# A change to a kernel

A Trainium2 kernel in Tile. Each change is traced through the code before it is run; then its result is given, and at the end why.

## The inputs

From the reference program:

~~~python
D_MODEL = 1024
BATCH = 1
SEQ = 128
DEPTH = 1
DEC_BATCH = 1
DEC_SEQ = 1024
PAST_LEN = 128
GRID_W = 64
N_ATT_HEADS = 8
DIFF_HEAD_DIM = 64
V_HEAD_DIM = 2 * DIFF_HEAD_DIM
QK_WIDTH = N_ATT_HEADS * 2 * DIFF_HEAD_DIM
D_ATT = N_ATT_HEADS * V_HEAD_DIM
D_LRU = 1024
N_LRU_BLOCKS = 8
LRU_BLOCK = D_LRU // N_LRU_BLOCKS
CONV_WIDTH = 4
LRU_C = 8.0
D_MIX = D_ATT + D_LRU
SPLITS = (QK_WIDTH, 2 * QK_WIDTH, 2 * QK_WIDTH + D_ATT, 2 * QK_WIDTH + 2 * D_ATT, 2 * QK_WIDTH + 2 * D_ATT + D_LRU)
D_IN_TOTAL = 2 * QK_WIDTH + 2 * D_ATT + 2 * D_LRU
ROPE_BASE = 10000.0
Q_BLOCK = 128
EPS = 1e-6
kernel_name = "hybrid_diffattn_rglru_prefix_step"
_drawn_inputs = setup_inputs
def setup_inputs(seed: int = 0) -> dict:
    key = jax.random.key(seed)
    ks = jax.random.split(key, 32)
    f32 = jnp.float32
    nrm = lambda k, s, sc: jax.random.normal(k, s, f32) * sc
    a0 = jax.random.uniform(ks[20], (DEPTH, 2, D_LRU), f32, 0.9, 0.999)
    s0 = a0 ** (1.0 / LRU_C)
    return {
        "x_prompt": nrm(ks[0], (BATCH, SEQ, D_MODEL), 1.0),
        "x_sample": nrm(ks[1], (DEC_BATCH, DEC_SEQ, D_MODEL), 1.0),
        "cache_k": nrm(ks[2], (DEC_BATCH, DEPTH, PAST_LEN, N_ATT_HEADS, 2 * DIFF_HEAD_DIM), 1.0),
        "cache_v": nrm(ks[3], (DEC_BATCH, DEPTH, PAST_LEN, N_ATT_HEADS, V_HEAD_DIM), 1.0),
        "state_lru": nrm(ks[4], (DEC_BATCH, DEPTH, 2, D_LRU), 0.5),
        "c": nrm(ks[5], (DEC_BATCH, D_MODEL), 1.0),
        "c_ctx": nrm(ks[6], (D_MODEL,), 1.0),
        "w_ada": nrm(ks[7], (DEPTH, D_MODEL, 3 * D_MODEL), 0.5 * D_MODEL ** -0.5),
        "b_ada": nrm(ks[8], (DEPTH, 3 * D_MODEL), 0.02),
        "g_pre": 1.0 + nrm(ks[9], (DEPTH, D_MODEL), 0.02),
        "w_in": nrm(ks[10], (DEPTH, D_MODEL, D_IN_TOTAL), D_MODEL ** -0.5),
        "lambda_q1": nrm(ks[11], (DEPTH, DIFF_HEAD_DIM), 0.1),
        "lambda_k1": nrm(ks[12], (DEPTH, DIFF_HEAD_DIM), 0.1),
        "lambda_q2": nrm(ks[13], (DEPTH, DIFF_HEAD_DIM), 0.1),
        "lambda_k2": nrm(ks[14], (DEPTH, DIFF_HEAD_DIM), 0.1),
        "g_subln": 1.0 + nrm(ks[15], (DEPTH, V_HEAD_DIM), 0.02),
        "conv_w": nrm(ks[16], (DEPTH, CONV_WIDTH, D_LRU), CONV_WIDTH ** -0.5),
        "conv_b": nrm(ks[17], (DEPTH, D_LRU), 0.02),
        "w_rgate": nrm(ks[18], (DEPTH, 2, N_LRU_BLOCKS, LRU_BLOCK, LRU_BLOCK), LRU_BLOCK ** -0.5),
        "b_rgate": nrm(ks[19], (DEPTH, 2, D_LRU), 0.02),
        "w_igate": nrm(ks[21], (DEPTH, 2, N_LRU_BLOCKS, LRU_BLOCK, LRU_BLOCK), LRU_BLOCK ** -0.5),
        "b_igate": nrm(ks[22], (DEPTH, 2, D_LRU), 0.02),
        "lru_lambda": jnp.log(s0) - jnp.log1p(-s0),
        "w_out": nrm(ks[23], (DEPTH, D_MIX, D_MODEL), D_MIX ** -0.5),
        "g_post": 1.0 + nrm(ks[24], (DEPTH, D_MODEL), 0.02),
    }
def setup_inputs(seed=0):
    import zlib
    import numpy as np
    out = dict(_drawn_inputs(seed))
    spreads = {}
    factors = {'cache_k': 8.0,
     'cache_v': 8.0,
     'state_lru': 3.653,
     'g_pre': 2.991,
     'lambda_q1': 3.533,
     'lambda_k1': 8.0,
     'lambda_q2': 8.0,
     'lambda_k2': 8.0,
     'g_subln': 26.343,
     'b_rgate': 8.0,
     'b_igate': 7.495,
     'g_post': 22.65}
    for name, (base, spread) in spreads.items():
        noise = np.random.default_rng([zlib.crc32(name.encode()), seed]).standard_normal(out[name].shape)
        drawn = base * np.exp(spread * noise) if base else spread * noise
        out[name] = __import__('jax').numpy.asarray(drawn.astype(out[name].dtype))
    for name, factor in factors.items():
        out[name] = (out[name] * factor).astype(out[name].dtype)
    return out
~~~

## The kernel

This version passes the check below. Parts that the changes do not touch are left out, as marked.

~~~python
from contextlib import ExitStack
import numpy as np
import concourse.bass as bass
import concourse.tile as tile
from concourse import mybir
from concourse._compat import with_exitstack
from concourse.masks import make_identity
F32 = mybir.dt.float32
F32R = mybir.dt.float32r
F16 = mybir.dt.float16
I32 = mybir.dt.int32
AF = mybir.ActivationFunctionType
ALU = mybir.AluOpType
AX = mybir.AxisListType
PSUM = bass.MemoryType.PSUM
DRAM = bass.MemoryType.DRAM
P = 128
D = 1024
KT = D // P
NH = 8
HD = 64
CTX = 128
LAT = 1024
T = CTX + LAT
CH = 384
NCH = T // CH
KEYS = CTX + LAT
NT = T // P
UW = 1158
UC = UW // 3
ULAT = 130
EPS = 1e-6
SC = 32.0
# ... lines 34 to 40 stand in the diff
    for count, a, b in SPANS:
        done, phase = 0, 0
        for n in range(a, b + 1):
            left = count - done
            want = count * (n + 1 - a) / (b + 1 - a) - done
            first = 1 if phase == 3 else 0
            if phase == 0:
                second = 3
            elif phase == 3:
                second = 3 if want > 3.0 else 2
            else:
                second = 4 - phase
            second = left - first if n == b else min(second, left - first)
            out[n] = (first, second)
            done += first + second
            phase = (phase + first + second) % 4
        assert done == count, (count, done)
    return out
GRANULES = _granules()
LAG = 4
VSC = 2.0 ** 14
VEC_LAYOUT = [
    ("b_ada", 24), ("g_pre", 8), ("conv_w", 32), ("conv_b", 8), ("b_rgate", 16),
    ("b_igate", 16), ("lru_lambda", 16), ("state_lru", 16), ("g_subln", 1), ("cond", 16),
]
VEC_OFF = {}
_o = 0
for _n, _w in VEC_LAYOUT:
    VEC_OFF[_n] = (_o, _o + _w)
    _o += _w
NVEC = _o
@with_exitstack
def hybrid_step_kernel(ctx: ExitStack, tc: tile.TileContext, io):
    nc = tc.nc
    V, S, G, PE = nc.vector, nc.scalar, nc.gpsimd, nc.tensor
    const = ctx.enter_context(tc.tile_pool(name="const", bufs=1))
    dr = ctx.enter_context(tc.tile_pool(name="dr", bufs=1, space=DRAM))
    def f(ap):
        return ap.bitcast(F32)
    def move(out, in_):
        nc.sync.dma_start(out=f(out), in_=f(in_))
    def split_lo(eng, lo, val, hi):
        eng.tensor_tensor(out=lo, in0=val, in1=f(hi), op=ALU.subtract)
# ... lines 84 to 87 left out
    qs = [dr.tile([P, 3, T], F32R, name=f"qs{h}") for h in range(NH)]
    ks = dr.tile([P, 2, NH, T + CTX], F32R, name="ks")
    vs = [dr.tile([P, 2, 2, 10, P], F16, name=f"vs{i}") for i in range(NH // 2)]
    sgs = [dr.tile([P, T], F32, name=f"sgs{h}") for h in range(NH)]
    mixg = [dr.tile([P, len(g), 2, T], F32R, name=f"mix{i}") for i, g in enumerate(GROUPS)]
    mix = {kt: mixg[i][:, j] for i, g in enumerate(GROUPS) for j, kt in enumerate(g)}
# ... lines 94 to 103 left out
    G.memset(onesf, 1.0)
    G.memset(epsc, EPS)
    make_identity(nc, ident)
    epsh = const.tile([P, NH], F32, name="epsh")
# ... lines 108 to 121 left out
            V.tensor_scalar(out=yi, in0=x.bitcast(I32), scalar1=1, scalar2=None, op0=ALU.logical_shift_right)
        elif k == 2:
            V.tensor_scalar(out=yi, in0=yi, scalar1=-1, scalar2=0x5F3759DF, op0=ALU.mult, op1=ALU.add)
        elif k == 3:
            V.tensor_scalar(out=x, in0=x, scalar1=-0.5, scalar2=None, op0=ALU.mult)
        elif k % 3 == 1:
            V.tensor_tensor(out=t, in0=y, in1=y, op=ALU.mult)
        elif k % 3 == 2:
            V.tensor_tensor(out=t, in0=t, in1=x, op=ALU.mult)
        else:
            V.scalar_tensor_tensor(out=y, in0=t, scalar=1.5, in1=y, op0=ALU.add, op1=ALU.mult)
    NEWTON = range(1, 13)
    tiles = [(h, i) for h in range(NH - 1) for i in range(NT)] + [(NH - 1, i) for i in (3, 4, 5, 6, 7, 8, 1, 2, 0)]
    NTL = len(tiles)
    kts, vts, qts, ots, kqs, st = {}, {}, {}, {}, {}, {}
    wo_raws = {}
    def load_wo(kt, half):
        wo_raws[kt, half] = kp.tile([P, 512], F32, tag="wor", name=f"wor{kt}_{half}", bufs=4)
        nc.sync.dma_start(out=wo_raws[kt, half], in_=io["w_out"][kt * P:(kt + 1) * P, half * 512:(half + 1) * 512])
    wos = {}
    def split_wo(kt, half, eng=G):
        wh = kp.tile([P, 512], F32R, tag="woh", name=f"woh{kt}_{half}", bufs=8)
        wl = kp.tile([P, 512], F32R, tag="wol", name=f"wol{kt}_{half}", bufs=8)
        S.copy(out=wh, in_=wo_raws[kt, half])
        split_lo(eng, wl, wo_raws[kt, half], wh)
        wos[kt, half] = (wh, wl)
    def load_k(h, mp):
        if mp == 0:
            kts[h] = kp.tile([P, 2, T + CTX], F32R, tag="kt", name=f"kt{h}")
        move(out=kts[h][:, mp], in_=ks[:, mp, h])
    def load_v(h):
        vts[h] = kp.tile([P, 2, 10, P], F16, tag="vt", name=f"vt{h}")
# ... lines 154 to 160 stand in the diff
        def big(name):
            return psa.tile([P, 3, 512], F32, tag="big", name=name)
        def small(name):
            return psa.tile([P, 512], F32, tag="small", name=name, bufs=5)
        hp = pa.enter_context(tc.tile_pool(name="hp", bufs=1))
        hTh = [hp.tile([P, T], F32R, name=f"hTh{k}") for k in range(KT)]
        hTl = [hp.tile([P, T], F32R, name=f"hTl{k}") for k in range(KT)]
        wp = pa.enter_context(tc.tile_pool(name="wp", bufs=2))
        order = []
        for pr in range(4):
            for m in range(2):
                order += [(16 + pr, m), (20 + pr, m)]
        for pr in range(4):
            order += [(b + pr, m) for b in (0, 4, 8) for m in range(2)]
        for pr in range(4):
            order += [(12 + pr, m) for m in range(2)]
        raws, wts = {}, {}
        cnt = {"load": 0, "split": 0, "tick": 0}
        def w_load():
            i = cnt["load"]
            if i < len(order):
                pair, m = order[i]
                raws[i] = wp.tile([P, KT, P], F32, tag="wraw", name=f"wraw{i}", bufs=3)
                nc.sync.dma_start(out=raws[i], in_=io["w_in"][2 * pair + m])
                cnt["load"] += 1
        def w_split():
            i = cnt["split"]
            if i < len(order):
                pair, m = order[i]
                if m == 0:
                    wts[pair] = tuple(wp.tile([P, 2, KT, P], F32R, tag=t, name=f"{t}{pair}") for t in ("whi", "wlo"))
                hi, lo = wts[pair]
                S.copy(out=hi[:, m], in_=raws[i])
                split_lo(G, lo[:, m], raws[i], hi[:, m])
# ... lines 195 to 197 left out
        def after(d, fn):
            later.setdefault(cnt["tick"] + d, []).append(fn)
        def tick():
            cnt["tick"] += 1
            for fn in later.pop(cnt["tick"], []):
                fn()
        def chunk(acc, pair, m, j, k0=0, k1=KT):
            hi, lo = wts[pair]
            c = slice(j * CH, (j + 1) * CH)
            for k in range(k0, k1):
                mm3(acc[:, :CH], hi[:, m, k], lo[:, m, k], hTh[k][:, c], hTl[k][:, c], k == 0, k == KT - 1)
        with ExitStack() as stp:
            sp = stp.enter_context(tc.tile_pool(name="sp", bufs=1))
            sw = stp.enter_context(tc.tile_pool(name="sw", bufs=2))
# ... lines 212 to 221 left out
            xt = [sp.tile([P, T], F32, name=f"xt{k}") for k in range(KT)]
# ... lines 223 to 245 left out
            qsum = sp.tile([P, T], F32, name="qsum")
            xc = sp.tile([P, NT], F32, name="xc0")
            yc = sp.tile([P, NT], F32, name="yc0")
            tcol = sp.tile([P, NT], F32, name="tc0")
# ... lines 250 to 271 left out
            def normed(k):
                V.tensor_tensor(out=xt[k].rearrange("p (j c) -> p j c", j=3), in0=xt[k].rearrange("p (j c) -> p j c", j=3),
                                in1=rb[:, :, :CH], op=ALU.mult)
            def modulate(k, eng=V):
                for w, a, b in ((1, 0, CTX), (0, CTX, T)):
                    if eng is V:
                        V.tensor_scalar(out=xt[k][:, a:b], in0=xt[k][:, a:b], scalar1=sc1[:, w, k:k + 1],
                                        scalar2=sh1[:, w, k:k + 1], op0=ALU.mult, op1=ALU.add)
                    else:
                        S.activation(out=xt[k][:, a:b], in_=xt[k][:, a:b], func=AF.Identity, scale=sc1[:, w, k:k + 1],
                                     bias=sh1[:, w, k:k + 1])
                S.copy(out=hTh[k], in_=xt[k])
            def h_lo(k):
                split_lo(V if k in (0, 3, 4, 6, 7) else G, hTl[k], xt[k], hTh[k])
            def sqsum(k):
                sq = qsum if k == 0 else sw.tile([P, T], F32, tag="sq", name=f"sq{k}", bufs=2)
                S.activation(out=sq, in_=xt[k], func=AF.Square)
                if k:
                    V.tensor_tensor(out=qsum, in0=qsum, in1=sq, op=ALU.add)
# ... lines 291 to 297 left out
            for t in range(NT):
                PE.matmul(ssq[:, t:t + 1], lhsT=qsum[:, t * P:(t + 1) * P], rhs=onesf[:, 0:1], start=True, stop=True)
            V.tensor_scalar(out=xc, in0=ssq[:, :NT], scalar1=1.0 / D, scalar2=EPS, op0=ALU.mult, op1=ALU.add)
            for k in NEWTON:
# ... lines 302 to 305 left out
            for t in range(NT):
# ... lines 307 to 388 left out
        for t_ in xp:
            G.memset(t_[:, 0:1], 0.0)
            G.memset(t_[:, 129:131], 0.0)
            G.memset(t_[:, 1155:UW + 3], 0.0)
        def x_evac(n, j, acc):
            x_ = xp[n % 2]
            if j == 0:
                S.copy(out=x_[:, 1:1 + CTX], in_=acc[:, :CTX])
                S.copy(out=x_[:, 131:131 + CH - CTX], in_=acc[:, CTX:CH])
            else:
                S.copy(out=x_[:, 131 + j * CH - CTX:131 + (j + 1) * CH - CTX], in_=acc[:, :CH])
# ... lines 400 to 423 left out
        def split_u(n):
            b = blk[n]
            b["ul"] = lp.tile([P, UW], F32R, tag="ul", name=f"ul{n}", bufs=1)
            split_lo(G, b["ul"], b["u"], b["uh"])
        def gate(n, d, kind):
            b = blk[n]
            gwh, gwl = b["gw"]
            ga = big(f"ga{n}_{d}_{kind}")
            for j in range(3):
                c = slice(j * UC, (j + 1) * UC)
                mm3(ga[:, j, :UC], gwh[:, kind + d], gwl[:, kind + d], b["uh"][:, c], b["ul"][:, c], True, True)
            b0 = VEC_OFF["b_igate" if kind else "b_rgate"][0] + 8 * d + n
            gs = lp.tile([P, UW], F32, tag=f"gs{kind}", name=f"gs{n}_{d}_{kind}")
            S.activation(out=gs.rearrange("p (j c) -> p j c", j=3), in_=ga[:, :, :UC], func=AF.Sigmoid,
                         bias=vec[:, b0:b0 + 1])
            b[d, kind] = gs
        def decays(n):
            b = blk[n]
            for d in range(2):
                sidx = 8 * d + n
                b["a", d] = lp.tile([P, UW], F32, tag="a", name=f"a{n}_{d}")
                S.activation(out=b["a", d], in_=b[d, 0], func=AF.Exp, scale=spn[:, sidx:sidx + 1])
                S.activation(out=b[d, 0], in_=b[d, 0], func=AF.Tanh, scale=spp[:, sidx:sidx + 1])
        def weights(n):
            b = blk[n]
            for d in range(2):
                w_ = b["w", d] = lp.tile([P, UW], F32, tag="w", name=f"w{n}_{d}")
                V.tensor_tensor(out=w_, in0=b["a", d], in1=b["a", d], op=ALU.mult)
                V.scalar_tensor_tensor(out=w_, in0=w_, scalar=1.0, in1=b[d, 0], op0=ALU.add, op1=ALU.mult)
        def gated(n, d):
            b = blk[n]
            G.tensor_tensor(out=b[d, 2], in0=b[d, 2], in1=b["u"], op=ALU.mult)
# ... lines 456 to 470 left out
        def silu(pool, tag, name, accs):
            sg = pool.tile([P, T], F32, tag=tag, name=name)
            for j in range(NCH):
                S.activation(out=sg[:, j * CH:(j + 1) * CH], in_=accs[j][:, :CH], func=AF.Sigmoid)
            return sg
        def silu_mult(sg, accs):
            for j in range(NCH):
                c = slice(j * CH, (j + 1) * CH)
                V.tensor_tensor(out=sg[:, c], in0=accs[j][:, :CH], in1=sg[:, c], op=ALU.mult)
        def both(n):
            hf, hb = blk[n]["w", 0], blk[n]["w", 1]
            for a, b in ((0, CTX), (ULAT, ULAT + LAT)):
                G.tensor_tensor(out=hf[:, a:b], in0=hf[:, a:b], in1=hb[:, a:b], op=ALU.add)
        def mixed(n):
            sg, hf = blk[n]["sg"], blk[n]["w", 0]
            for a, b, o in ((0, CTX, 0), (CTX, T, ULAT - CTX)):
                V.tensor_tensor(out=sg[:, a:b], in0=sg[:, a:b], in1=hf[:, a + o:b + o], op=ALU.mult)
        def mix_split(n):
            sg = blk[n]["sg"]
            mh = lp.tile([P, T], F32R, tag="a", name=f"lmh{n}")
            ml = lp.tile([P, T], F32R, tag="a", name=f"lml{n}")
            V.tensor_copy(out=mh, in_=sg)
            split_lo(G, ml, sg, mh)
            blk[n]["mix"] = (mh, ml)
        def mix_send(n):
            for i, m in enumerate(blk.pop(n)["mix"]):
                move(out=mix[KT + n][:, i], in_=m)
        def qk_evac(t_, which, j, acc):
            S.activation(out=t_[:, j * CH:(j + 1) * CH], in_=acc[:, :CH], func=AF.Copy, scale=1.0 if which else HD ** -0.5)
        def next_chunk(n, j):
            if n + 1 < NH:
                acc = small(f"x{n + 1}_{j}")
                chunk(acc, 16 + (n + 1) // 2, (n + 1) % 2, j)
                x_evac(n + 1, j, acc)
            else:
                if j == 0:
                    blk["q0"] = lp.tile([P, T], F32, tag="u", name="qfq0")
                qk_chunk(0, 0, blk["q0"], j)
        def qk_chunk(which, h, t_, j):
            acc = small(f"{'qk'[which]}{h}_{j}")
# ... lines 511 to 515 left out
        for n in range(NH):
# ... lines 517 to 530 left out
            for j in range(NCH):
                acc = small(f"g{n}_{j}")
                chunk(acc, 20 + n // 2, n % 2, j)
                gaccs.append(acc)
                if j == 0 and n + 1 < NH:
# ... lines 536 to 544 left out
            gate(n, 0, 0)
# ... lines 546 to 550 left out
            gate(n, 1, 0)
# ... lines 552 to 555 left out
            gate(n, 0, 2)
# ... lines 557 to 559 left out
            gate(n, 1, 2)
        def finish_state():
            nc.sync.dma_start(out=io["o_state"], in_=stout)
        p = NH - 1
# ... lines 564 to 575 left out
        def split_store(t_, w_, name, tags=("a", "w")):
            hi = lp.tile([P, T], F32R, tag=tags[0], name=f"hi{name}")
            lo = lp.tile([P, T], F32R, tag=tags[1], name=f"lo{name}")
            S.copy(out=hi[:, :w_], in_=t_)
            split_lo(G, lo[:, :w_], t_, hi[:, :w_])
            return hi[:, :w_], lo[:, :w_]
        def cached_keys():
            ck = lp.tile([P, NH * P], F32, tag="xp", name="ck")
            nc.sync.dma_start(out=ck, in_=io["cache_kT"].rearrange("p h c -> p (h c)"))
            cks = split_store(ck, NH * P, "ck")
            def send():
                for mp in range(2):
                    for part in range(2):
                        r = 64 * (mp ^ part)
                        move(out=ks[r:r + 64, mp, :, T:],
                             in_=cks[part][64 * mp:64 * mp + 64].rearrange("p (h c) -> p h c", h=NH))
# ... lines 592 to 600 left out
        def qk_block(which, h):
# ... lines 602 to 607 left out
            else:
                t_ = lp.tile([P, T], F32, tag="u", name=f"qf{name}")
# ... lines 610 to 623 left out
            def halves(tags=("a", "w")):
                d["hl"] = split_store(t_, T, name, tags)
            def send():
                hi, lo = d["hl"]
                if which == 0:
                    for m2 in range(2):
                        for r in (slice(0, 64), slice(64, 128)):
                            move(out=qs[h][r, m2], in_=hi[64 * m2:64 * m2 + 64])
                    move(out=qs[h][:, 2], in_=lo)
                else:
                    for mp in range(2):
                        for part, val in enumerate((hi, lo)):
                            r = 64 * (mp ^ part)
                            move(out=ks[r:r + 64, mp, h, 0:T], in_=val[64 * mp:64 * mp + 64])
# ... lines 638 to 640 left out
        def v_block(pr):
            vf = [lp.tile([P, 10, P], F32, tag="gs0", name=f"vf{pr}_{m}") for m in range(2)]
# ... lines 643 to 649 left out
            for t in range(NT):
                acc = small(f"v{pr}_{t}")
                a3 = acc[:, :2 * P].rearrange("p (m c) -> p m c", m=2)
                c = slice(t * P, (t + 1) * P)
# ... lines 654 to 685 left out
            def halves():
                d["v16"] = []
                for m in range(2):
                    v16 = lp.tile([P, 2, 10, P], F16, tag="gs2", name=f"v16_{pr}_{m}")
                    S.activation(out=v16[:, 0], in_=vf[m], func=AF.Copy, scale=sgv[:, m:m + 1])
# ... lines 691 to 702 left out
        def gate_step(i):
            half, k = divmod(i, KT)
            c = slice(half * 512, (half + 1) * 512)
# ... lines 706 to 721 left out
                    b_ = lp.tile([2, 2, 512], F32, tag="gw", name=f"gb{half}", bufs=1)
                    nc.sync.dma_start(out=b_[:, 0], in_=io["b_gate"][:, c].to_broadcast([2, 512]))
                    nc.sync.dma_start(out=b_[:, 1], in_=io["g_post"][:, c].to_broadcast([2, 512]))
                    V.tensor_tensor(out=b_[:, 0], in0=acc[0:2], in1=b_[:, 0], op=ALU.add)
                    V.tensor_tensor(out=b_[:, 0], in0=b_[:, 0], in1=b_[:, 1], op=ALU.mult)
                    nc.sync.dma_start(out=gate_d[:, c], in_=b_[:, 0])
            after(2, split)
            after(4, mult)
        for i in range(2 * KT):
            after(20 + 4 * i, (lambda i=i: gate_step(i)))
        for pr in range(NH // 2):
            for which in range(2):
                for m in range(2):
                    qk_block(which, 2 * pr + m)
            v_block(pr)
        def g_block(pool, h):
            gaccs = []
            for j in range(NCH):
                acc = small(f"ga{h}_{j}")
                chunk(acc, 12 + h // 2, h % 2, j)
                gaccs.append(acc)
                if j == 0:
                    w_split()
                tick()
            sg = silu(pool, "sg", f"sg{h}", gaccs)
            silu_mult(sg, gaccs)
            after(1, lambda: (nc.scalar if h == NH - 1 else nc.sync).dma_start(out=sgs[h], in_=sg))
        g_block(lp, 0)
        for _ in range(3):
            tick()
        lp_.close()
        kp = ctx.enter_context(tc.tile_pool(name="kp", bufs=2, side="right", reuse_waits="tile"))
# ... lines 754 to 760 stand in the diff
            load_wo(kt, 0)
        for h in range(1, NH):
            g_block(gp_, h)
            if h in (2, 4):
                for kt in GROUPS[0]:
                    split_wo(kt, h // 4)
                    if h == 2:
                        load_wo(kt, 1)
        tick()
    with ExitStack() as pb:
        psb = pb.enter_context(tc.tile_pool(name="psb", bufs=2, space=PSUM))
        kb = pb.enter_context(tc.tile_pool(name="kb", bufs=1, reuse_waits="tile"))
        op = pb.enter_context(tc.tile_pool(name="op", bufs=1, reuse_waits="tile"))
        acc_o = [op.tile([P, D], F32, name=f"acc{t}") for t in range(NT)]
        def big(name):
            return psb.tile([P, 3, 512], F32, tag="big", name=name)
        def small(name, tag):
            return psb.tile([P, 512], F32, tag=tag, name=name, bufs=1)
        lts = {}
        def load_lt(g, t):
            lts[g, t] = op.tile([P, 4, 2, P], F32R, tag="lt", name=f"lt{g}_{t}", bufs=4)
            move(out=lts[g, t].rearrange("p k s c -> p (k s) c"),
                 in_=mixg[g][:, :, :, t * P:(t + 1) * P].rearrange("p k s c -> p (k s) c"))
        def load_lt_pair(ts):
            tile_ = op.tile([P, 2, 4, P], F32R, tag="lt", name=f"lt3_{ts[0]}", bufs=4)
            for a, t in enumerate(ts):
                move(out=tile_[:, a], in_=mixg[3][:, :, :, t * P:(t + 1) * P].rearrange("p k s c -> p (k s) c"))
                lts[3, t] = tile_[:, a].rearrange("p (k s) c -> p k s c", k=2)
        def out_mm(po, g, t, half, i):
            lt, kts_ = lts[g, t], GROUPS[g]
            wh, wl = wos[kts_[i], half]
# ... lines 792 to 795 left out
        def out_mms_last(po, t, half):
            tc_ = slice(t * P, (t + 1) * P)
            for kt in (6, 7):
                m = last[kt]
                wh, wl = wos[kt, half]
                mm3(po, m[:, 0, tc_], m[:, 1, tc_], wh, wl, False, kt == 7)
# ... lines 802 to 807 left out
        last = {}
        def geom(i):
            return (0, CTX) if i == 0 else (CTX, KEYS)
        def scores(n, mp, between=None):
            h, i = tiles[n]
            key0, nk = geom(i)
            if mp == 0:
                st[n] = {"mx": kb.tile([P, 2], F32, tag="mx", name=f"mx{n}", bufs=4),
                         "sm": kb.tile([P, 1], F32, tag="sm", name=f"sm{n}", bufs=4)}
                if n % NT == 0:
                    kqs[h] = kb.tile([P, NT], F32, tag="kq", name=f"kq{h}", bufs=3)
            d = st[n]
            total = d["sm"] if mp else kqs[h][:, i:i + 1]
            w_ = min(CH, nk)
            sps = big(f"s{n}_{mp}")
            rows = slice(64 * mp, 64 * mp + 64)
            qt, kt_ = qts[h, i], kts[h]
            for j in range(nk // w_):
                c = slice(key0 + j * w_, key0 + (j + 1) * w_)
                PE.matmul(sps[:, j, :w_], lhsT=qt[:, mp], rhs=kt_[:, mp, c], start=True, stop=False)
                PE.matmul(sps[:, j, :w_], lhsT=qt[rows, 2], rhs=kt_[rows, mp, c], start=False, stop=True)
# ... lines 829 to 834 left out
            e_ = kb.tile([P, KEYS], F32, tag=f"e{mp}", name=f"e{n}_{mp}", bufs=2)
# ... lines 836 to 838 left out
        def recip(n):
            d = st[n]
            h, i = tiles[n]
            d["fa"] = kb.tile([P, 1], F32, tag="fa", name=f"fa{n}", bufs=4)
            V.reciprocal(out=d["fa"], in_=d["sm"])
            V.scalar_tensor_tensor(out=d["fa"], in0=d["fa"], scalar=lam, in1=kqs[h][:, i:i + 1], op0=ALU.mult,
                                   op1=ALU.mult)
        def combine(n):
            d = st[n]
            h, i = tiles[n]
            nk = geom(i)[1]
            e0, e1 = d["e", 0], d["e", 1]
            V.scalar_tensor_tensor(out=e1, in0=e1, scalar=d["fa"], in1=e0, op0=ALU.mult, op1=ALU.subtract)
            a16 = kb.tile([P, 2 * KEYS], F16, tag="a16", name=f"a16_{n}", bufs=2)
            S.copy(out=a16[:, 0:nk], in_=e1)
            G.tensor_tensor(out=a16[:, nk:2 * nk], in0=e1, in1=a16[:, 0:nk], op=ALU.subtract)
            d["t16"] = kb.tile([P, 2 * NT, P], F16, tag="t16", name=f"t16_{n}", bufs=5)
            nc.sync.dma_start_transpose(out=d["t16"][:, :2 * nk // P], in_=a16[:, :2 * nk])
        def pv(n):
            h, i = tiles[n]
            nkt = geom(i)[1] // P
            if n % NT == 0:
                ots[h] = kb.tile([P, T], F32, tag="ot", name=f"ot{h}", bufs=2)
            vt, t16 = vts[h], st[n]["t16"]
            acc = small(f"pv{n}", "pv")
            for j in range(nkt):
                vj = 0 if i == 0 else j + 1
                mm3(acc[:, :P], vt[:, 0, vj], vt[:, 1, vj], t16[:, j], t16[:, nkt + j], j == 0, j == nkt - 1)
            S.copy(out=ots[h][:, i * P:(i + 1) * P], in_=acc[:, :P])
            del st[n]
        heads = {}
        def head(h):
            heads[h] = {"y": kb.tile([P, NT], F32, tag="y_", name=f"y_{h}", bufs=2),
                        "tt": kb.tile([P, NT], F32, tag="tt", name=f"tt{h}", bufs=2),
                        "xc": kb.tile([P, NT], F32, tag="xc", name=f"xc{h}", bufs=2)}
# ... lines 874 to 882 stand in the diff
            else:
                S.activation(out=sq, in_=ot, func=AF.Square)
            kq, tt = kqs[h][:, t0:t1], d["tt"][:, t0:t1]
            V.tensor_tensor(out=tt, in0=kq, in1=kq, op=ALU.mult)
            V.tensor_scalar(out=tt, in0=tt, scalar1=epsh[:, h:h + 1], scalar2=None, op0=ALU.mult)
        def sums(h, t0, t1):
            d = heads[h]
            so = small(f"so{h}_{t0}", "pv")
            for j in range(t1 - t0):
                PE.matmul(so[:, j:j + 1], lhsT=d["sq"][:, j * P:(j + 1) * P], rhs=onesf[:, 0:1], start=True, stop=True)
            V.scalar_tensor_tensor(out=d["xc"][:, t0:t1], in0=so[:, :t1 - t0], scalar=1.0 / P, in1=d["tt"][:, t0:t1],
                                   op0=ALU.mult, op1=ALU.add)
        def root(h, k, t0, t1):
            d = heads[h]
            newton(k, d["xc"][:, t0:t1], d["y"][:, t0:t1], d["tt"][:, t0:t1])
        def scale(h, j):
            d = heads[h]
            rp = small(f"rp{h}_{j}", "pv")
            for i in range(3):
                PE.matmul(rp[:, i * P:(i + 1) * P], lhsT=d["y"][:, 3 * j + i:3 * j + i + 1].to_broadcast([P, P]), rhs=ident,
                          start=True, stop=True)
            ot = ots[h][:, j * CH:(j + 1) * CH]
            V.scalar_tensor_tensor(out=ot, in0=ot, scalar=gsub, in1=rp[:, :CH], op0=ALU.mult, op1=ALU.mult)
        def gate(h, eng, c):
            ot = ots[h][:, c]
            eng.tensor_tensor(out=ot, in0=ot, in1=heads[h]["sg"][:, c], op=ALU.mult)
        def store(h, eng, mo, c):
            ot = ots[h][:, c]
# ... lines 911 to 944 stand in the diff
        def before(n, fn):
            early.setdefault(n, []).append(fn)
        hs = (0, 1)
        turn = [(t, hf) for hf in hs for t in range(3)]
        turn += [(t, hf) for t in range(3, 6) for hf in hs]
        turn += [(t, hf) for hf in hs for t in range(6, NT)]
        units = [(g, t, hf) for g in range(3) for t, hf in turn]
        stream = [(x, i) for x in units for i in range(4)]
        first_at, when = {}, {}
        pos = 0
        for n in sorted(GRANULES):
            for x, i in stream[pos:pos + sum(GRANULES[n])]:
                first_at.setdefault(x, n)
                when[x] = n
            pos += sum(GRANULES[n])
        for hf in hs:
            for g in range(1, 4):
                kts_ = GROUPS[g] if g < 3 else (4, 5, 6, 7)
                q = when[g - 1, NT - 1, hf]
                for i, kt in enumerate(kts_):
# ... lines 965 to 995 stand in the diff
        cur = {"pos": 0}
        def granules(count):
            for (g, t, half), i in stream[cur["pos"]:cur["pos"] + count]:
                if i == 0:
                    evac()
                    cur["po"] = small(f"po{g}_{t}_{half}", "po")
                out_mm(cur["po"], g, t, half, i)
                if i == 3:
                    pending.append((cur["po"], g == 0, t, half))
            cur["pos"] += count
            if pending and pending[0][1] and count < 2:
                evac()
        def evac():
            for x in pending:
                out_evac(*x)
            del pending[:]
        def period(n):
            here = GRANULES.get(n, (0, 0))
            evac()
# ... lines 1015 to 1022 stand in the diff
                    elif n % NT == 6:
                        load_v(h + 1)
                scores(n, 0, lambda: granules(here[0]))
            evac()
# ... lines 1027 to 1035 stand in the diff
            if n < NTL:
                scores(n, 1)
            granules(here[1])
            run(sched.get(n, []))
        for n in range(NTL):
            period(n)
        torder = [i for _, i in tiles[-NT:]]
        gb = {}
        res, fin = {}, {}
        def residual(t):
            k = torder.index(t)
            tag = f"e{k % 2}" if k < 4 else "t16"
            xr = kb.tile([P, D], F32, tag=tag, name=f"xr{t}", bufs=2 if k < 4 else 5)
            nc.sync.dma_start(out=xr, in_=io["x_prompt"] if t == 0 else io["x_sample"][(t - 1) * P:t * P])
            res[t] = xr
        def gate_rows():
            gb["t"] = kp.tile([P, 2, D], F32, tag="kt", name="gb")
            for w in range(2):
                nc.sync.dma_start(out=gb["t"][:, w], in_=gate_d[w:w + 1].to_broadcast([P, D]))
            gb["junk"] = kp.tile([P, D], F32, tag="vt", name="junk")
        def finish_stats(t):
            ss = kb.tile([P, 1], F32, tag="mx", name=f"ss{t}", bufs=4)
            S.activation(out=gb["junk"], in_=acc_o[t], func=AF.Square, accum_out=ss)
            rt = kb.tile([P, 1], F32, tag="sm", name=f"frt{t}", bufs=4)
            S.activation(out=rt, in_=ss, func=AF.Sqrt, scale=1.0 / D, bias=epsc)
            og = kb.tile([P, D], F32, tag="a16", name=f"og{t}", bufs=2)
            G.tensor_tensor(out=og, in0=acc_o[t], in1=gb["t"][:, 1 if t == 0 else 0], op=ALU.mult)
            fin[t] = (ss, rt, og)
        def finish(t):
            ss, rt, og = fin.pop(t)
            xr = res.pop(t)
            r0 = kb.tile([P, 1], F32, tag="fa", name=f"r0{t}", bufs=4)
            V.reciprocal(out=r0, in_=rt)
            V.tensor_scalar(out=ss, in0=ss, scalar1=1.0 / D, scalar2=EPS, op0=ALU.mult, op1=ALU.add)
            V.tensor_tensor(out=ss, in0=ss, in1=r0, op=ALU.mult)
            V.scalar_tensor_tensor(out=ss, in0=ss, scalar=-0.5, in1=r0, op0=ALU.mult, op1=ALU.mult)
            V.scalar_tensor_tensor(out=r0, in0=ss, scalar=1.5, in1=r0, op0=ALU.add, op1=ALU.mult)
            V.scalar_tensor_tensor(out=xr, in0=og, scalar=r0, in1=xr, op0=ALU.mult, op1=ALU.add)
            nc.sync.dma_start(out=io["o_p"] if t == 0 else io["o_s"][(t - 1) * P:t * P], in_=xr)
        openp = {}
        def opened(half):
            b = big(f"open{half}")
            for a, t in enumerate(torder[:3]):
                openp[t, half] = b[:, a]
                out_mms(b[:, a], 3, t, half)
        def closed(t):
            for half in hs:
                out_mms_last(openp[t, half], t, half)
                out_evac(openp[t, half], False, t, half)
            finish_stats(t)
        bank = {"i": 0}
        def whole_unit(t, half):
            b = bank["i"] = bank["i"] + 1
            po = big(f"tb{b}")[:, 0] if b % 3 else small(f"tb{b}", "po")
            out_mms(po, 3, t, half)
            out_mms_last(po, t, half)
            out_evac(po, False, t, half)
        for i, kt in enumerate((4, 5, 6, 7)):
# ... lines 1094 to 1119 stand in the diff
                whole_unit(t, half)
            finish_stats(t)
            finish(torder[k + 2])
        finish(torder[-1])
def _rope_tables():
    half = HD // 2
    nf = half // 2
    inv = (np.float32(10000.0) ** (-np.arange(nf, dtype=np.float32) * np.float32(2.0) / np.float32(half))).astype(np.float32)
    t = np.arange(LAT)
    row = (t // GRID_W).astype(np.float32)
    col = (t % GRID_W).astype(np.float32)
    tab = np.zeros((2, P, LAT), np.float32)
    for p in range(P):
        d = p % HD
        pos = row if d < half else col
        ang = pos * inv[d % nf]
        tab[0, p] = np.cos(ang)
        tab[1, p] = np.sin(ang) * np.float32(-1.0 if (d % half) < nf else 1.0)
    return tab
_OUTS = [("o_p", (CTX, D)), ("o_s", (LAT, D)), ("o_k", (CTX, D)), ("o_v", (CTX, D)), ("o_state", (P, 16))]
def _layouts(inputs):
    a = {k: np.asarray(v) for k, v in inputs.items()}
    fm = lambda v, n: v.reshape(n, P).T
    cond = np.stack([a["c"].reshape(KT, P), a["c_ctx"].reshape(KT, P)], axis=1).reshape(2 * KT, P).T
    parts = {
        "b_ada": fm(a["b_ada"], 24), "g_pre": fm(a["g_pre"], 8), "conv_w": fm(a["conv_w"], 32),
        "conv_b": fm(a["conv_b"], 8), "b_rgate": fm(a["b_rgate"], 16), "b_igate": fm(a["b_igate"], 16),
        "lru_lambda": fm(a["lru_lambda"], 16), "state_lru": fm(a["state_lru"], 16),
        "g_subln": fm(a["g_subln"], 1), "cond": cond,
    }
    xp, xs = a["x_prompt"].reshape(CTX, D), a["x_sample"].reshape(LAT, D)
    xT = np.concatenate([xp, xs], axis=0).T.reshape(KT, P, T).transpose(1, 0, 2)
    out = {
        "vecs": np.concatenate([parts[n] for n, _ in VEC_LAYOUT], axis=1),
# ... lines 1154 to 1162 left out
        "cache_kT": a["cache_k"].reshape(CTX, NH, P).transpose(2, 1, 0),
        "cache_v": a["cache_v"].reshape(CTX, D),
        "w_rgate": a["w_rgate"].reshape(2, NH, P, P),
        "w_igate": a["w_igate"].reshape(2, NH, P, P),
# ... lines 1167 to 1169 left out
def kernel(**inputs):
# ... lines 1171 to 1184 left out
    got = {name: r[f"out_{name}_dram"] for name, _ in _OUTS}
    state = np.ascontiguousarray(got["o_state"].T.reshape(1, 1, 2, D))
    return (got["o_p"].reshape(1, CTX, D), got["o_s"].reshape(1, LAT, D),
            got["o_k"].reshape(1, 1, CTX, NH, P), got["o_v"].reshape(1, 1, CTX, NH, P), state)
~~~

## The check

Each version is built for the chip and then run in the instruction-level simulator with its race detector on. The run must end, and the outputs must be finite and agree with the reference within bounds. A version can fail by a data race, a semaphore race, a deadlock, NaN or inf, wrong values, a read of memory that it has not written, or a refusal by the build. The simulator fills memory that was never written with NaN and refuses most reads of bytes that still belong to an earlier tile. Tile gives a tile its slot at its first write; tiles of one tag take their slots in the order in which the code first writes them, while other ready work may be reordered; a deadlock over slots is found when the kernel is built.

## Change 1, to the kernel above

~~~diff
--- before.py
+++ after.py
@@ -34,7 +34,6 @@
 LAM_INIT = 0.2
 GRID_W = 64
 GROUPS = [(8, 9, 10, 11), (12, 13, 14, 15), (0, 1, 2, 3), (4, 5)]
-DELAYS = (0, 1, 1, 2, 2, 3, 4, 5)
 SPANS = ((144, 0, 48), (72, 49, 71))
 def _granules():
     out = {}
@@ -154,7 +153,7 @@
         nc.sync.dma_start(out=vts[h], in_=vs[h // 2][:, h % 2])
     def load_q(n):
         h, i = tiles[n]
-        qts[h, i] = kp.tile([P, 3, P], F32R, tag="qt", name=f"qt{h}_{i}", bufs=5)
+        qts[h, i] = kp.tile([P, 3, P], F32R, tag="qt", name=f"qt{h}_{i}", bufs=4)
         move(out=qts[h, i], in_=qs[h][:, :, i * P:(i + 1) * P])
     with ExitStack() as pa:
         psa = pa.enter_context(tc.tile_pool(name="psa", bufs=1, space=PSUM))
@@ -754,7 +753,7 @@
         gp_ = pa.enter_context(tc.tile_pool(name="gp", bufs=2, reuse_waits="tile"))
         for n in range(2):
             load_k(0, n)
-        for n in range(4):
+        for n in range(3):
             load_q(n)
         load_v(0)
         for kt in GROUPS[0]:
@@ -874,9 +873,9 @@
         def gates(h):
             heads[h]["sg"] = kb.tile([P, T], F32, tag="x2", name=f"sga{h}")
             nc.sync.dma_start(out=heads[h]["sg"], in_=sgs[h])
-        def squares(h, sq, t0, t1):
+        def squares(h, t0, t1):
             d = heads[h]
-            d["sq"] = sq
+            sq = d["sq"] = kb.tile([P, (t1 - t0) * P], F32, tag="sq", name=f"osq{h}_{t0}")
             ot = ots[h][:, t0 * P:t1 * P]
             if h < NH - 1:
                 G.tensor_tensor(out=sq, in0=ot, in1=ot, op=ALU.mult)
@@ -911,34 +910,59 @@
             S.copy(out=mo[:, 0, c], in_=ot)
             split_lo(eng, mo[:, 1, c], ot, mo[:, 0, c])
         whole = slice(0, T)
-        def head_end(h):
+        def head_plan(h):
+            b = NT * h + LAG
+            order = (1, 2, 0) if h == NH - 1 else (0, 1, 2)
             d = {}
-            def begin():
-                head(h)
-                gates(h)
+            at_period(b + 2, lambda: head(h))
+            for k, j in enumerate(order):
+                third = (lambda j=j: squares(h, 3 * j, 3 * j + 3)), (lambda j=j: sums(h, 3 * j, 3 * j + 3))
+                if h == NH - 1:
+                    lasts[j] = third
+                    if k == 0:
+                        at_period(b + 3, third[0])
+                        at_period(b + 4, lambda: last_root(j))
+                        at_period(b + 5, lambda: last_end(j))
+                else:
+                    at_period(b + 3 * k + 3, third[0])
+                    at_period(b + 3 * k + 4, third[1])
+            if h == NH - 1:
+                return
+            def store_to():
                 if h < NH - 2:
                     d["mo"] = kb.tile([P, 2, T], F32R, tag="mo", name=f"amo{h}")
-                    squares(h, f(d["mo"][:, 0]), 0, NT)
                 else:
-                    squares(h, kb.tile([P, T], F32, tag="mo", name=f"osq{h}"), 0, NT)
-            def end(eng):
-                if h < NH - 2:
-                    store(h, eng, d["mo"], whole)
-                else:
-                    last[h] = kp.tile([P, 2, T], F32R, tag="kt", name=f"mix{h}")
-                    store(h, eng, last[h], whole)
-            steps = [(0, begin), (1, lambda: sums(h, 0, NT))]
-            steps += [(2, (lambda k=k: root(h, k, 0, NT))) for k in NEWTON]
-            steps += [(3 + j, (lambda j=j: scale(h, j))) for j in range(3)]
-            steps += [(5, lambda: gate(h, G, whole)), (6, lambda: end(G))]
+                    d["mo"] = last[h] = kp.tile([P, 2, T], F32R, tag="kt", name=f"mix{h}")
+                store(h, G, d["mo"], whole)
+            before(b + 8, lambda: gates(h))
+            fast = h in (3, 5, 6)
+            for k in NEWTON:
+                at_period(b + 10 + (0 if fast or k < 7 else 1), (lambda k=k: root(h, k, 0, NT)))
+            if fast:
+                at_period(b + 11, lambda: scale(h, 0))
+                before(b + 12, lambda: scale(h, 1))
+                at_period(b + 12, lambda: scale(h, 2))
+                e = b + 12
+            else:
+                for j in range(3):
+                    at_period(b + 12 + j, (lambda j=j: scale(h, j)))
+                e = b + 14
+            at_period(e, lambda: gate(h, G, whole))
+            at_period(e + 1, store_to)
             if h < NH - 2:
-                steps += [(7, lambda: move(out=mix[h], in_=d["mo"]))]
-            return steps
-        def third(j):
-            h, t0, t1, c = NH - 1, 3 * j, 3 * j + 3, slice(j * CH, (j + 1) * CH)
-            return ([(lambda: squares(h, kp.tile([P, CH], F32, tag="qt", name=f"osq7_{j}", bufs=5), t0, t1))],
-                    [(lambda: sums(h, t0, t1))] + [(lambda k=k: root(h, k, t0, t1)) for k in NEWTON],
-                    [(lambda: scale(h, j)), (lambda: gate(h, V, c)), (lambda: store(h, V, last[h], c))])
+                at_period(e + 2, lambda: move(out=mix[h], in_=d["mo"]))
+        lasts = {}
+        def last_root(j):
+            lasts[j][1]()
+            for k in NEWTON:
+                root(NH - 1, k, 3 * j, 3 * j + 3)
+        def last_end(j):
+            c = slice(j * CH, (j + 1) * CH)
+            if NH - 1 not in last:
+                last[NH - 1] = kb.tile([P, 2, T], F32R, tag="mo", name="mix7")
+            scale(NH - 1, j)
+            gate(NH - 1, V, c)
+            store(NH - 1, V, last[NH - 1], c)
         sched, early = {}, {}
         def at_period(n, fn):
             sched.setdefault(n, []).append(fn)
@@ -965,31 +989,24 @@
                     before(q - 3 + i if hf == 0 else when[g - 1, NT - 1, 0] + 2 + i // 2, (lambda kt=kt, hf=hf: load_wo(kt, hf)))
                     if q + 3 < NTL:
                         at_period(q + i, (lambda kt=kt, hf=hf: split_wo(kt, hf)))
-        firsts, lasts = {}, {}
+        firsts, ends = {}, {}
         for g, t, hf in units:
             firsts.setdefault((g, t), first_at[g, t, hf])
-            lasts[g, t] = when[g, t, hf]
+            ends[g, t] = when[g, t, hf]
         seq = sorted(firsts, key=lambda k: (firsts[k], k))
         for i, k in enumerate(seq):
-            free = lasts[seq[i - 4]] + 1 if i >= 4 else -2
+            free = ends[seq[i - 4]] + 1 if i >= 4 else -2
             n = max(free, firsts[k] - 3)
             assert n < firsts[k], (k, n, firsts[k])
             before(n, (lambda k=k: load_lt(*k)))
         for a, ts in enumerate(((3, 4), (5, 6), (7, 8), (0, 1))):
-            before(max(65 + a, lasts[seq[len(seq) - 4 + a]] + 1), (lambda ts=ts: load_lt_pair(ts)))
+            before(max(65 + a, ends[seq[len(seq) - 4 + a]] + 1), (lambda ts=ts: load_lt_pair(ts)))
         def run(fns):
             for fn in fns:
                 fn()
-        thirds = {}
-        def begin_last():
-            head(NH - 1)
-            last[NH - 1] = kb.tile([P, 2, T], F32R, tag="mo", name="mix7")
-            for j in range(3):
-                thirds[j] = third(j)
-        at_period(NTL - 2, lambda: (begin_last(), run(thirds[1][0])))
-        before(NTL - 1, lambda: gates(NH - 1))
-        at_period(NTL - 1, lambda: run(thirds[1][1]))
-        at_period(NTL, lambda: run(thirds[1][2]))
+        for h in range(NH):
+            head_plan(h)
+        before(NTL, lambda: gates(NH - 1))
         for n in range(-6, 0):
             run(early.get(n, []) + sched.get(n, []))
         pending = []
@@ -1015,8 +1032,8 @@
             run(early.get(n, []))
             if n < NTL:
                 h = n // NT
-                if n and n + 3 < NTL:
-                    load_q(n + 3)
+                if n and n + 2 < NTL:
+                    load_q(n + 2)
                 if h + 1 < NH:
                     if n % NT in (2, 4):
                         load_k(h + 1, (n % NT - 2) // 2)
@@ -1027,9 +1044,6 @@
             m = n - LAG
             if 0 <= m < NTL:
                 pv(m)
-                if m % NT == NT - 1 and m < NTL - 1:
-                    for delay, fn in head_end(m // NT):
-                        at_period(n + 1 + (DELAYS[delay] if m // NT in (3, 5, 6) else delay), fn)
             if 0 <= n - 1 < NTL:
                 recip(n - 1)
                 combine(n - 1)
@@ -1094,26 +1108,26 @@
             split_wo(kt, 1, V if i % 2 else G)
         period(NTL)
         opened(0)
-        run(thirds[2][0])
+        lasts[2][0]()
         period(NTL + 1)
         gate_rows()
         opened(1)
-        run(thirds[2][1])
+        last_root(2)
         period(NTL + 2)
         for t in torder[:4]:
             residual(t)
         closed(torder[0])
-        run(thirds[2][2])
+        last_end(2)
         period(NTL + 3)
-        run(thirds[0][0])
+        lasts[0][0]()
         closed(torder[1])
         finish(torder[0])
-        run(thirds[0][1])
+        last_root(0)
         load_lt_pair((2,))
         for t in torder[4:]:
             residual(t)
         closed(torder[2])
-        run(thirds[0][2])
+        last_end(0)
         finish(torder[1])
         for k, t in enumerate(torder[3:]):
             for half in hs:
~~~

### Trace

1. Hunks in order.
- `DELAYS` goes.
- Tag "qt" (`kp`, [P,3,P] F32R) drops from 5 slots to 4. The preload becomes 3 tiles and the prefetch distance `n + 2`.
- `squares` takes its scratch from the new `kb` tag "sq" (one slot) instead of "mo" or "qt".
- `head_end` and `third` become `head_plan`, with `last_root`, `last_end` and the dict `lasts`. This touches "x2", "mo", "kt", "y_", "tt", "xc" and the PSUM tag "pv".
- The lt bookkeeping renames `lasts` to `ends`.
- `begin_last` and its four schedule lines go; `head_plan(h)` is called for all heads, and `before(NTL, gates)` is added.
- The registration of head ends in `period` goes.
- The tail calls `lasts[j][0]`, `last_root(j)` and `last_end(j)`.

2. Is every q tile loaded once, before its scores? The preload gives n=0,1,2. `if n and n + 2 < NTL: load_q(n + 2)` gives 3 at period 1, 4 at period 2, 37 at period 35, and 71 at period 69. There is no gap. Tile n+2 takes the slot of tile n-2, whose scores were issued at period n-2. No slot cycle arises, and `osq7_*` no longer uses that tag.

3. Space: "qt" loses one slot of 3*128*4 = 1536 B per partition. "sq" adds 384*4 = 1536 B, because both callers pass thirds (t1-t0 = 3). The sum is level, and no other tag grows in shape: `mix7` and `amo` are 2*1152*4 = 9216 B as before.

4. Does a middle head keep its order? Take h=2, b=22.
- `head` is called at 24. Squares come at 25, 28 and 31, and sums at 26, 29 and 32.
- `pv(m)` runs in period m+4, so tiles 18..20 are done by period 24, 21..23 by 27 and 24..26 by 30. Each third is complete before its squares.
- Root steps below 7 run at 32. They are appended after the third sums, so all of xc is written by then. The rest run at 33.
- Scales run at 34, 35 and 36, then the gate at 36. `store_to` is at 37 and the move at 38.
- `gates` is before 30, which precedes the gate.
- `ots[4]` is first written at period 40, after the last use of `ots[2]` at 37.
- `heads[4]` comes at 42, and `kqs[5]` at 45, later than the last squares at 31.

These orders hold.

5. Fast heads: for h=3, b=31. Root is at 41, scale 0 at 42, scale 1 before 43, scale 2 and the gate at 43, and the store at 44. For h=6, b=58: root at 68, gate at 70, store at 71. `mix6` takes a "kt" slot left by `kt6`, whose scores ended at period 62. "x2" holds `sga6` until 70, and `sga7` comes before 72. "mo" holds `amo5` until its move at 63, and `mix7` follows later. No slot deadlock appears.

6. Do the single-slot "sq" tiles cycle? For h<7 each is written by `squares` and read by its `sums` one period later, before the next third's squares. For regular heads this closes by `at_period(b + 3 * k + 4, third[1])`.

7. Now head 7: b = 63+4 = 67 and order = (1, 2, 0). The loop's first trip has k=0, j=1. The pair `third` binds `j=j`, so `third[0]` is squares(7,3,6), set for period 70. Tiles 3, 4 and 5 come out of `pv` at periods 67, 68 and 69, so that read is good.

8. The next two lines are `at_period(b + 4, lambda: last_root(j))` and `at_period(b + 5, lambda: last_end(j))`. Neither has a default argument. What is j when they run? The lambdas hold the variable of `head_plan`. The loop goes on to j=2 and j=0, then `if h == NH - 1: return`. The function-scope j therefore stays at 0, and each call of `head_plan` has its own cell, so no later call changes it. The calls become last_root(0) at period 71 and last_end(0) at period 72, where third 1 was squared.

9. Follow last_root(0) at period 71. `lasts[0][1]()` is sums(7,0,3).
- It takes `d["sq"]`, the tile `osq7_3` with the squares of third 1, so the PE reads written bytes.
- Then `V.scalar_tensor_tensor(out=d["xc"][:, t0:t1], in0=so[:, :t1 - t0], ..., in1=d["tt"][:, t0:t1]` reads `tt7[:, 0:3]`.
- The writers of `heads[7]["tt"]` so far are the two V instructions of squares(7,3,6), on columns 3:6 alone. `squares` for 0..2 comes only in the tail, through `lasts[0][0]()`.

Columns 0:3 of `tt7` are unwritten under that tile. The "tt" tag has 2 slots, so these bytes were last those of `tt5`. The read fits "still holds another tile's data".

10. Could something write those columns earlier? `newton` writes its temporary t only after sums in the same call. `head(7)` at period 69 only makes tiles. No memset of those columns is printed. Data dependencies cannot bring the tail's writer ahead of a read that the program issues earlier, so the defect holds on any schedule.

11. Continue to last_end(0) at period 72. scale(7,0) reads `ots[7][:, 0:384]`. Its columns belong to i=0, 1 and 2, which are tiles 71, 69 and 70 and reach `pv` at periods 75, 73 and 74. In period 72, `pv(68)` writes i=8. So this also reads unwritten columns in the slot of `ots[5]`. Later, last_root(1) is never called, so `mix7[:, :, 384:768]` is never stored. `closed(torder[0])` (t=3) has `out_mms_last` read m[:, 0, 384:512] for kt=7, a third unwritten read.

12. The lt renaming: `ends` fills the same (g, t) keys as before and feeds both uses, while `lasts` now holds only thirds. The tail runs `lasts[2][0]`, `last_root(2)` and `last_end(2)` with literal arguments, so those bind properly. `last_end` creates `mix7` if absent, and `gates(7)` precedes it at period 72.

13. Operands: `sq` is F32 in SBUF, written by G for h<7 and by S for h=7. PE reads it against `onesf`. GpSimd touches no PSUM in the changed lines, and no rule is met there.

14. Weighing: slots and space show no build failure, and the regular heads keep their order. The late-bound j of head 7 is certain. Its first effect is the read of `tt7[:, 0:3]` in period 71, before any number can reach an output. Wrong values would follow only if that read were allowed, and NaN is less apt since the slot has held `tt5`. The forecast is a refused read of memory not written by its tile.

Verdict before the run: it reads memory that it has not written, or goes out of bounds (chance of passing: 3 in 100).

### Result

The version read memory that it had not written, or went out of bounds.

~~~text
RuntimeError: Attempt to read data for sbuf tensor tt7_11793 (id: 1249) accessed memory that's potentially conflicting with
  - tt5_10322 (line 871, id: 1068)
~~~

## Trying a fix

Steps 8 and 9 found it: the two lambdas of head 7 read the loop's final `j` = 0, so period 71 runs `sums` on columns 0:3 of `tt7`, whose slot last held `tt5`. The repair must bind `j` = 1 when each lambda is made, as `third` does.

~~~diff
--- before.py
+++ after.py
@@ -922,6 +922,6 @@
                     if k == 0:
                         at_period(b + 3, third[0])
-                        at_period(b + 4, lambda: last_root(j))
-                        at_period(b + 5, lambda: last_end(j))
+                        at_period(b + 4, (lambda j=j: last_root(j)))
+                        at_period(b + 5, (lambda j=j: last_end(j)))
                 else:
                     at_period(b + 3 * k + 3, third[0])
~~~

With `j` bound to 1, period 71 sums columns 3:6, which `squares` wrote in period 70, and period 72 scales and stores tiles 3 to 5, which `pv` wrote by period 69. The tail then handles thirds 2 and 0. No tile or byte is added. The remaining risk is a second fault hidden until now; the traced periods speak against one. Chance of passing: 88 in 100.

The patched version passed the check.

The pass confirms that binding `j` cures the fault; the patched version was not run on a chip. It adds no ordering and gives up no overlap and no part of the change. The two lines were tested together, so neither is proven alone. Another way, not run, is to mend the same pair of calls with a literal, `last_root(1)` and `last_end(1)`, as the tail does for thirds 2 and 0.

## Why change 1 failed

The rule comes from Python: a lambda without a default reads its variable when called, not when made. Before the change, `third(j)` received `j` as a parameter, so the lambdas it made kept their own value, and the schedule named `thirds[1]` outright.

A chip would be harmed too (not run): by the code it would use stale values, scale columns of `ots[7]` that `pv` has not yet written, and never store `mix7[:, :, 384:768]`, which `out_mms_last` reads.

The trace in hindsight. The forecast was right, by the real cause. Step 8 decided it by asking what j holds when the two lambdas run, and step 9 followed that to the columns read. One wording is loose: step 3 speaks of "both callers" of `squares`, but a single line calls it, with `squares(h, 3 * j, 3 * j + 3)`; its width of 384 columns holds. Step 11 gives the missing `last_root(1)` as the reason why the middle third of `mix7` is never stored; the store is in `last_end(1)`, which is not called either, so its conclusion holds. The periods 70, 71 and 72, the `pv` periods 67 to 69 and 73 to 75, and the level 1536 B exchange all recount. The later reads of step 11, of unwritten `ots[7]` columns and of the missing middle third of `mix7`, are absent from the patched version, where `last_root(1)` and `last_end(1)` run. Its pass also settles the slot questions of steps 2, 5 and 6. Steps 8 and 9 rest on printed lines; step 10 reads `newton` from its printed part alone.

To carry over. When a change defers calls through lambdas made in a loop, check for each one whether the loop variable is bound when the lambda is made, by a default or as a parameter of an enclosing function. If it is not, run the deferred call with the value that the variable holds at the time of the call, which after the loop is its last value unless it is assigned again, and compare the columns it reads with those already written.
